# A change to a kernel

A Trainium2 kernel in Tile for eight cores. Each change is traced through the code before it is run; then its result is given, and at the end why.

## The inputs

From the reference program:

~~~python
D_MODEL = 2048
BATCH = 1
SEQ = 256
DEPTH = 2
D_MIX = D_MODEL
N_GROUPS = 4
GROUP_W = D_MIX // N_GROUPS
HEAD_DIM = 128
N_HEADS = GROUP_W // HEAD_DIM
DIFF_QK_DIM = HEAD_DIM // 2
MOBA_BLOCK = 256
MOBA_TOPK = 3
MOBA_Q_CHUNK = 64
GLA_DK = HEAD_DIM // 2
GLA_DV = HEAD_DIM
GLA_RANK = 16
GLA_TAU = 16.0
GLA_CHUNK = 64
Q_BLOCK = 128
ROPE_THETA = 500000.0
ROPE_FRACTION = 4
RMS_EPS = 1e-6
FOX_F_BIAS_CENTER = 3.0
SEGMENTS = (
    ("fox_q", GROUP_W), ("fox_k", GROUP_W), ("fox_v", GROUP_W),
    ("fox_f", N_HEADS), ("fox_g", GROUP_W),
    ("diff_q", GROUP_W), ("diff_k", GROUP_W), ("diff_v", GROUP_W), ("diff_g", GROUP_W),
    ("moba_q", GROUP_W), ("moba_k", GROUP_W), ("moba_v", GROUP_W), ("moba_g", GROUP_W),
    ("gla_q", N_HEADS * GLA_DK), ("gla_k", N_HEADS * GLA_DK), ("gla_v", N_HEADS * GLA_DV),
    ("gla_a", GLA_RANK), ("gla_g", GROUP_W),
)
D_IN = sum(w for _, w in SEGMENTS)
kernel_name = "hymba_fox_diff_moba_gla_block"
def setup_float32(seed: int = 0) -> dict:
    key = jax.random.key(0)
    ks = jax.random.split(key, 11)
    f32 = jnp.float32
    nrm = jax.random.normal
    x = nrm(ks[0], (BATCH, SEQ, D_MODEL), f32)
    norm_g = 1.0 + 0.02 * nrm(ks[1], (DEPTH, D_MODEL), f32)
    w_in = nrm(ks[2], (DEPTH, D_MODEL, D_IN), f32) * D_MODEL ** -0.5
    fox_fb = FOX_F_BIAS_CENTER + 0.1 * nrm(ks[3], (DEPTH, N_HEADS), f32)
    diff_lam = 0.1 * nrm(ks[4], (DEPTH, 4, DIFF_QK_DIM), f32)
    diff_norm_g = 1.0 + 0.02 * nrm(ks[5], (DEPTH, HEAD_DIM), f32)
    gla_wa2 = nrm(ks[6], (DEPTH, GLA_RANK, N_HEADS * GLA_DK), f32) * GLA_RANK ** -0.5
    gla_ba = 0.1 * nrm(ks[7], (DEPTH, N_HEADS * GLA_DK), f32)
    gla_norm_g = 1.0 + 0.02 * nrm(ks[8], (DEPTH, GLA_DV), f32)
    w_out = nrm(ks[9], (DEPTH, D_MIX, D_MODEL), f32) * D_MIX ** -0.5
    final_norm_g = 1.0 + 0.02 * nrm(ks[10], (D_MODEL,), f32)
    return {"x": x, "norm_g": norm_g, "w_in": w_in, "fox_fb": fox_fb, "diff_lam": diff_lam,
            "diff_norm_g": diff_norm_g, "gla_wa2": gla_wa2, "gla_ba": gla_ba,
            "gla_norm_g": gla_norm_g, "w_out": w_out, "final_norm_g": final_norm_g}
def setup_float32(seed=0):
    import zlib
    import numpy as np
    out = dict(_drawn_inputs(seed))
    spreads = {}
    factors = {'fox_fb': 54.248,
     'diff_norm_g': 8.0,
     'gla_ba': 3.264,
     'gla_norm_g': 7.087,
     'final_norm_g': 8.205}
    for name, (base, spread) in spreads.items():
        noise = np.random.default_rng([zlib.crc32(name.encode()), seed]).standard_normal(out[name].shape)
        drawn = base * np.exp(spread * noise) if base else spread * noise
        out[name] = jnp.asarray(drawn.astype(out[name].dtype))
    for name, factor in factors.items():
        out[name] = (out[name] * factor).astype(out[name].dtype)
    return out
def setup_inputs():
    return {k: jnp.asarray(v).astype(jnp.bfloat16) for k, v in setup_float32(0).items()}
~~~

## The kernel

This version passes the check below. Parts that the changes do not touch are left out, as marked.

~~~python
import math
import numpy as np
import concourse.bass as bass
from concourse import mybir
AF = mybir.ActivationFunctionType
OP = mybir.AluOpType
AX = mybir.AxisListType
BF = mybir.dt.bfloat16
F32 = mybir.dt.float32
D = 2048
SEQ = 256
EPS = 1e-6
NEG = -1e30
SIG_FLOOR = -44.0
DIFF, FOX, MOBA, GLA = range(4)
SLOT_ROWS = (2, 3, 0, 1, 4, 5, 6, 7)
def input_shard_spec():
    return {}
def _bf16(a):
    import ml_dtypes
    return np.ascontiguousarray(a).astype(ml_dtypes.bfloat16)
def _rope_tables(width, rot, groups):
# ... lines 23 to 29 left out
    for g in range(groups):
# ... lines 31 to 35 left out
        for i in range(half):
            r[o + half + i, o + i] = 1.0
            r[o + i, o + half + i] = 1.0
    return c, s, r
def kernel(tc, ins, outs):
    nc = tc.nc
# ... lines 42 to 48 left out
    mc, ms, mr = _rope_tables(128, 32, 1)
# ... lines 50 to 58 left out
    with tc.sbuf_pool(name="per", bufs=1) as per, tc.sbuf_pool(name="wk", bufs=1) as wk, \
            tc.sbuf_pool(name="wk2", bufs=2) as wk2, tc.psum_pool(name="pp", bufs=8) as pp, \
            tc.manual_schedule(engines={mybir.EngineType.PE, mybir.EngineType.Activation, mybir.EngineType.DVE, mybir.EngineType.SP}):
        def P(shape, dt, name):
            return per.tile(shape, dt, name=name, tag=name)
        def W(shape, dt, name):
            return wk.tile(shape, dt, name=name, tag=name)
        def W2(shape, dt, name):
            return wk2.tile(shape, dt, name=name, tag=name)
        def PS():
            return pp.tile([128, 512], F32, name="bank", tag="bank")
        def PSB():
            return pp.tile([128, 1024], BF, name="bank", tag="bank")
        warm = P([128, 512], BF, "warm")
        nc.vector.memset(warm[:], 0.0)
        ones_b = P([128, 128], BF, "ones_b")
# ... lines 75 to 77 left out
        epst = P([128, 1], F32, "epst")
# ... lines 79 to 82 left out
        ident = P([128, 128], BF, "ident")
# ... lines 84 to 104 left out
        nc.scalar.preload_act_table_set("natural_log_exp_and_others")
        def keep_warm(n, width=512):
            ps = PS()
            for _ in range(n):
                nc.tensor.matmul(ps[:, 0:width], lhsT=warm[:, 0:128], rhs=warm[:, 0:width], start=True, stop=True)
# ... lines 110 to 112 left out
        def load_w(l, seg, p):
            src, n = segs[seg]
            rows = w_in[l, :, :].rearrange("(two k p) c -> p k two c", p=128, two=2) if l == 0 else w_in[l, :, :].rearrange("(k two p) c -> p k two c", p=128, two=2)
            return nc.sync.dma_start(out=wt[l][seg, p][:], in_=rows[:, :, p, bass.ds(src, n)])
        def load_wo(l, p):
            return nc.sync.dma_start(out=wo[l][p][:], in_=w_out[l, :, :].rearrange("(k two p) c -> p k two c", p=128, two=2)[:, :, p, bass.ds(pid * 256, 256)])
# ... lines 119 to 139 left out
        par2 = P([8, 128], BF, "par2")
# ... lines 141 to 144 left out
        lamt = P([128, 2, 4, 64], BF, "lamt")
        nc.gpsimd.dma_start(out=lamt[:], in_=ins["diff_lam"][:, :, :].partition_broadcast(128))
        fbt = P([128, 2, 2], BF, "fbt")
# ... lines 148 to 180 left out
        def x_squares(hf):
            for i in range(2 * hf, 2 * hf + 2):
                nc.scalar.activation(junk[:, 0, :], xs[i][:, 0, :], AF.Square, accum_out=ssp[:, 0, i:i + 1])
                nc.vector.scalar_tensor_tensor(junk[:, 1, :], xs[i][:, 1, :], 1.0, xs[i][:, 1, :], OP.mult, OP.mult, accum_out=ssp[:, 1, i:i + 1])
            if hf == 1:
                nc.vector.tensor_reduce(ss0[:], ssp[:], AX.X, OP.add)
        x_half(0)
        x_squares(0)
        def rstd_of(dst, src, n):
            tmp = W2(list(dst.shape), F32, f"rs_ln{dst.shape[1]}")
            nc.scalar.activation(tmp[:], src, AF.Ln, bias=epst[0:dst.shape[0], :], scale=1.0 / n)
            nc.scalar.activation(dst, tmp[:], AF.Exp, scale=-0.5)
        rst = P([128, 2], F32, "rst")
        rbc = P([128, SEQ], F32, "rbc")
        csr = P([128, 2, SEQ], BF, "csr")
        dgr = P([128, 2, 128], F32, "rs_diag")
        def row_stats(ss):
            rstd_of(rst[:], ss, D)
            for a in range(2):
                nc.vector.tensor_scalar(dgr[:, a, :], ident_f[:], rst[:, a:a + 1], None, OP.mult)
        def row_bcast():
            ps = PS()
            nc.tensor.matmul(ps[:, 0:256], lhsT=ones_f[:, 0:128], rhs=dgr[:].rearrange("p a b -> p (a b)"), start=True, stop=True)
            return ps
        def rope_tab():
            nc.vector.tensor_tensor(csr[:], typt[:].rearrange("p (a b) -> p a b", a=2), rbc[:].unsqueeze(1).to_broadcast([128, 2, SEQ]), OP.mult)
        lam = P([128, 2], F32, "lam")
        lp = P([128, 2, 2, 64], F32, "lp")
        lsum = P([128, 4], F32, "lsum")
        fb = P([128, 2, 2], F32, "fb")
        parx = P([128, 8], F32, "parx")
        ng = P([128, 4], F32, "ng")
        def params():
            nc.vector.tensor_copy(fb[:], fbt[:])
            nc.vector.tensor_tensor(lp[:], lamt[:, :, 0::2, :], lamt[:, :, 1::2, :], OP.mult)
            nc.vector.tensor_reduce(lsum[:], lp[:].rearrange("p a b c -> p (a b) c"), AX.X, OP.add)
            nc.scalar.activation(lsum[:], lsum[:], AF.Exp)
            pst = PSB()
            nc.tensor.transpose(pst[:, 0:8], par2[:], ident[0:8, 0:8])
            nc.vector.tensor_copy(parx[:], pst[:, 0:8])
            for l in range(2):
                li = 0.8 - 0.6 * math.exp(-0.3 * l)
                nc.vector.tensor_tensor(lam[:, l:l + 1], lsum[:, 2 * l + 1:2 * l + 2], lsum[:, 2 * l:2 * l + 1], OP.subtract)
                nc.vector.tensor_scalar(lam[:, l:l + 1], lam[:, l:l + 1], -li, None, OP.add)
                nc.vector.tensor_scalar(ng[:, l:l + 1], parx[:, 2 + l:3 + l], 1.0 - li, None, OP.mult)
            nc.vector.tensor_copy(ng[:, 2:4], parx[:, 4:6])
        mix = [[P([128, SEQ], BF, f"mix{l}{h}") for h in range(2)] for l in range(2)]
        def layer(l, xt):
            w = wt[l]
            rb2 = rbc[:].unsqueeze(1).to_broadcast([128, 2, SEQ])
            v2 = lambda ap: ap.rearrange("p (a b) -> p a b", a=2)
            first = l == 0
            def proj(s, n=2, ps=None, ph=(0, 1)):
                ps = PS() if ps is None else ps
                for p in ph:
                    for h in range(n):
                        for i in range(8):
                            nc.tensor.matmul(ps[:, h * 256:(h + 1) * 256], lhsT=w[s, p][:, i, h * 128:(h + 1) * 128], rhs=xt(i, p),
                                             start=(p == 0 and i == 0 and h == 0), stop=(p == 1 and i == 7), skip_group_check=True)
                return ps
            def proj_h(s, h, ps=None, ph=(0, 1)):
                ps = PS() if ps is None else ps
                for p in ph:
                    for i in range(8):
                        nc.tensor.matmul(ps[:, 0:256], lhsT=w[s, p][:, i, h * 128:(h + 1) * 128], rhs=xt(i, p), start=(p == 0 and i == 0), stop=(p == 1 and i == 7))
                return ps
            pq_ = proj("q", ph=(0,))
            if first:
                x_half(1)
                x_squares(1)
            proj("q", ps=pq_, ph=(1,))
            row_stats((ss0 if first else ss1)[:])
            pk_ = proj("k", ph=(0,))
            rps = row_bcast()
            if first:
                params()
            proj("k", ps=pk_, ph=(1,))
            def proj_e(n):
                ps = PS()
                for p in range(2):
                    for a in range(2):
                        for i in range(8):
                            nc.tensor.matmul(ps[:, a * 16:a * 16 + n], lhsT=xt(i, p)[:, a * 128:(a + 1) * 128], rhs=w["e", p][:, i, 0:n],
                                             start=(p == 0 and i == 0 and a == 0), stop=(p == 1 and i == 7), skip_group_check=True)
                return ps
            def proj_v(a, ps=None, ph=(0, 1)):
                ps = PS() if ps is None else ps
                for p in ph:
                    for i in range(8):
                        nc.tensor.matmul(ps[:, 0:256], lhsT=xt(i, p)[:, a * 128:(a + 1) * 128], rhs=w["v", p][:, i, :], start=(p == 0 and i == 0), stop=(p == 1 and i == 7))
                return ps
            def evac_v(ps, a):
                va = W([128, 256], BF, f"vs{a}")
                nc.vector.tensor_scalar(va[:], ps[:, 0:256], rst[:, a:a + 1], None, OP.mult)
                return va
            def gate_g(ps, h):
                g = W([128, SEQ], BF, f"g{h}")
                nc.vector.tensor_tensor(g[:], ps[:, 0:256], rbc[:], OP.mult)
                gc = W([128, SEQ], BF, f"gc{h}")
                nc.vector.tensor_scalar(gc[:], g[:], SIG_FLOOR, None, OP.max)
                return g, gc
            def gate_s(gg, h):
                s = W([128, SEQ], F32, f"gs{h}")
                nc.scalar.activation(s[:], gg[1][:], AF.Exp, scale=-1.0)
                nc.scalar.activation(s[:], s[:], AF.Ln, bias=1.0)
                nc.scalar.activation(gg[1][:], s[:], AF.Exp, scale=-1.0)
            def gate_m(gg, h, ngc):
                gt = W([128, SEQ], BF, f"gate{h}")
                if ngc is not None:
                    nc.vector.scalar_tensor_tensor(gt[:], gg[0][:], ngc, gg[1][:], OP.mult, OP.mult)
                else:
                    nc.vector.tensor_tensor(gt[:], gg[0][:], gg[1][:], OP.mult)
                return gt
            def pv(vs, pt, h):
                o = PS()
                nc.tensor.matmul(o[:, 0:256], lhsT=vs[0][:, h * 128:(h + 1) * 128], rhs=pt[:, 0:256], start=True, stop=False)
                nc.tensor.matmul(o[:, 128:256], lhsT=vs[1][:, h * 128:(h + 1) * 128], rhs=pt[:, 256:384], start=False, stop=True)
                return o
            def mean_sq(o):
                sq = W2([128, SEQ], BF, "sq")
                nc.scalar.activation(sq[:], o[:, 0:256], AF.Square)
                m = PS()
                nc.tensor.matmul(m[:, 0:256], lhsT=ones_b[:], rhs=sq[:], start=True, stop=True)
                return m
            def inv_rms(m):
                r = W2([128, SEQ], BF, "rn")
                rstd_of(r[:], m[:, 0:256], 128)
                return r
            def rope_raw(ps, scale):
                raw = W2([128, 512], BF, "raw")
                nc.scalar.activation(raw[:], ps[:], AF.Copy, scale=scale)
                return raw
            def rope_apply(raw, name):
                pr = PS()
                nc.tensor.matmul(pr[:], lhsT=rot, rhs=raw[:], start=True, stop=True)
                t1 = W2([128, 2, SEQ], BF, "t1")
                t2 = W2([128, 2, SEQ], BF, "t2")
                nc.vector.tensor_tensor(t1[:], v2(raw[:]), csr[:, 0, :].unsqueeze(1).to_broadcast([128, 2, SEQ]), OP.mult)
                nc.vector.tensor_tensor(t2[:], v2(pr[:]), csr[:, 1, :].unsqueeze(1).to_broadcast([128, 2, SEQ]), OP.mult)
                q = W([128, 2, SEQ], BF, name)
                nc.vector.tensor_tensor(q[:], t1[:], t2[:], OP.add)
                return q
            def scores(pairs, bias):
                ss = [PS() for _ in pairs]
                for s in ss:
                    nc.tensor.matmul(s[:, 0:128], lhsT=ident[:], rhs=mask, start=True, stop=False, skip_group_check=True)
                    nc.tensor.matmul(s[:, 256:384], lhsT=ident[:], rhs=mask, start=False, stop=False, skip_group_check=True)
                for s, (qh, kh) in zip(ss, pairs):
                    nc.tensor.matmul(s[:, 0:128], lhsT=qh[:, 0:128], rhs=kh[:, 0:128], start=False, stop=bias is None, skip_group_check=True)
                    nc.tensor.matmul(s[:, 128:384], lhsT=qh[:, 128:256], rhs=kh[:, 0:256], start=False, stop=bias is None, skip_group_check=True)
                if bias is not None:
                    for i, s in enumerate(ss):
                        nc.tensor.matmul(s[:, 0:128], lhsT=bias[0][i], rhs=bias[1][:, 0:128], start=False, stop=True, skip_group_check=True)
                        nc.tensor.matmul(s[:, 128:384], lhsT=bias[0][i], rhs=bias[1], start=False, stop=True, skip_group_check=True)
                return ss
            def negmax(s, tag):
                nm = W([128, 2], F32, f"nm{tag}")
                nc.vector.tensor_reduce(nm[:, 0:1], s[:, 0:128], AX.X, OP.max, negate=True)
                nc.vector.tensor_reduce(nm[:, 1:2], s[:, 128:384], AX.X, OP.max, negate=True)
                return nm
            def expo(s, nm, tag):
                p = W([128, 384], BF, f"p{tag}")
                sm = W([128, 2], F32, f"sm{tag}")
                nc.scalar.activation(p[:, 0:128], s[:, 0:128], AF.Exp, bias=nm[:, 0:1], accum_out=sm[:, 0:1])
                nc.scalar.activation(p[:, 128:384], s[:, 128:384], AF.Exp, bias=nm[:, 1:2], accum_out=sm[:, 1:2])
                return p, sm
            def diag(sm, tag, neglam=None):
                rs = W([128, 2], F32, f"rs{tag}")
                nc.vector.reciprocal(rs[:], sm[:])
                dg = W([128, 2, 128], BF, f"dg{tag}")
                for a in range(2):
                    if neglam is None:
                        nc.vector.tensor_scalar(dg[:, a, :], ident[:], rs[:, a:a + 1], None, OP.mult)
                    else:
                        nc.vector.tensor_scalar(dg[:, a, :], ident[:], rs[:, a:a + 1], neglam, OP.mult, OP.mult)
                return dg
            def transposed(pairs, h):
                ps = PS()
                for blk, (lo, a) in enumerate(((0, 0), (128, 1), (256, 1))):
                    for i, (p, dg) in enumerate(pairs):
                        nc.tensor.matmul(ps[:, blk * 128:(blk + 1) * 128], lhsT=p[:, lo:lo + 128], rhs=dg[:, a, :], start=(i == 0), stop=(i == len(pairs) - 1))
                pt = W([128, 384], BF, f"pt{h}")
                nc.scalar.activation(pt[:], ps[:, 0:384], AF.Copy)
                return pt
            for arm in tc.Switch(typ, 4):
                nc.vector.tensor_copy(rbc[:], rps[:, 0:256])
                if arm == GLA:
                    aps_ = proj_e(16)
                    ab = W([128, 2, 16], BF, "ab")
                    for a in range(2):
                        nc.vector.tensor_scalar(ab[:, a, :], aps_[:, a * 16:(a + 1) * 16], rst[:, a:a + 1], None, OP.mult)
                    aps = PSB()
                    for a in range(2):
                        nc.tensor.transpose(aps[0:16, a * 128:(a + 1) * 128], ab[:, a, :], ident[:])
                    aT = W([16, SEQ], BF, "aT")
                    nc.vector.tensor_copy(aT[:], aps[0:16, 0:256])
                    lps = PS()
                    nc.tensor.matmul(lps[:, 0:256], lhsT=wa2[:, l, :], rhs=aT[:], start=True, stop=True)
                    z = W([128, SEQ], F32, "gz")
                    nc.vector.tensor_scalar(z[:], lps[:, 0:256], parx[:, 6 + l:7 + l], None, OP.add)
                    za = W([128, SEQ], F32, "gza")
                    nc.scalar.activation(za[:], z[:], AF.Abs)
                    nc.scalar.activation(za[:], za[:], AF.Exp, scale=-1.0)
                    nc.scalar.activation(za[:], za[:], AF.Ln, bias=1.0)
                    qs = W([128, SEQ], F32, "gq")
                    nc.vector.scalar_tensor_tensor(qs[:], pq_[:, 0:256], 64 ** -0.5, rbc[:], OP.mult, OP.mult)
                    ks = W([128, SEQ], F32, "gk")
                    nc.vector.tensor_tensor(ks[:], pk_[:, 0:256], rbc[:], OP.mult)
                    g0 = proj_h("g", 0)
                    ls = W([128, SEQ], F32, "gls")
                    nc.vector.scalar_tensor_tensor(ls[:], z[:], 0.0, za[:], OP.min, OP.subtract)
                    cu = W([128, SEQ], F32, "gcu")
                    nc.vector.tensor_tensor_scan(cu[:], ones_f[:], ls[:], 0.0, OP.mult, OP.add)
                    dq = W([128, SEQ], F32, "gdq")
                    dk = W([128, 768], F32, "gdk")
                    kt = W([128, 768], BF, "gkt")
                    offs = (0, 128, 256, 512)
                    for b in range(4):
                        n = 128 if b < 2 else 256
                        rf = cu[:, 64 * b + 31:64 * b + 32]
                        nc.vector.tensor_scalar(dq[:, 64 * b:64 * b + 64], cu[:, 64 * b:64 * b + 64], rf, 1280.0, OP.subtract, OP.min)
                        nc.vector.tensor_scalar(dk[:, offs[b]:offs[b] + n], cu[:, 0:n], rf, -1280.0, OP.subtract, OP.max)
                    nc.scalar.activation(dq[:], dq[:], AF.Exp, scale=1.0 / 16.0)
                    nc.scalar.activation(dk[:], dk[:], AF.Exp, scale=-1.0 / 16.0)
                    gg0 = gate_g(g0, 0)
                    qt = W([128, SEQ], BF, "gqt")
                    nc.vector.tensor_tensor(qt[:], qs[:], dq[:], OP.mult)
                    nc.vector.tensor_tensor(v2(kt[:, 0:256]), v2(dk[:, 0:256]), ks[:, 0:128].unsqueeze(1).to_broadcast([128, 2, 128]), OP.mult)
                    nc.vector.tensor_tensor(v2(kt[:, 256:768]), v2(dk[:, 256:768]), ks[:].unsqueeze(1).to_broadcast([128, 2, 256]), OP.mult)
                    gate_s(gg0, 0)
                    vp0 = proj_v(0)
                    vs = [evac_v(vp0, 0)]
                    vp1 = proj_v(1)
                    vs.append(evac_v(vp1, 1))
                    g1 = proj_h("g", 1, ph=(0,))
                    tri16 = typt[:, 0:128].bitcast(mybir.dt.int32)
                    pts, sps = [], []
                    for h in range(2):
                        r = slice(64 * h, 64 * h + 64)
                        s = PS()
                        for b in range(4):
                            nc.tensor.matmul(s[:, 64 * b:64 * b + 64], lhsT=kt[r, offs[b]:offs[b] + 128], rhs=qt[r, 64 * b:64 * b + 64], start=True, stop=True)
                            if b >= 2:
                                c0 = 256 + 64 * (b - 2)
                                nc.tensor.matmul(s[:, c0:c0 + 64], lhsT=kt[r, offs[b] + 128:offs[b] + 256], rhs=qt[r, 64 * b:64 * b + 64], start=True, stop=True)
                        sps.append(s)
                    proj_h("g", 1, g1, ph=(1,))
                    for h, s in enumerate(sps):
                        pt = W([128, 384], BF, f"pt{h}")
                        nc.gpsimd.memset(pt[:], 0.0)
                        nc.vector.copy_predicated(pt[:, 0:128], tri16, s[:, 0:128])
                        nc.scalar.activation(pt[:, 128:256], s[:, 128:256], AF.Copy)
                        nc.vector.copy_predicated(pt[:, 256:384], tri16, s[:, 256:384])
                        pts.append(pt)
                    ngc = ng[:, 2 + l:3 + l]
                    gt0 = gate_m(gg0, 0, ngc)
                    os_ = [pv(vs, pts[h], h) for h in range(2)]
                    ms = [mean_sq(o) for o in os_]
                    keep_warm(6)
                    gg1 = gate_g(g1, 1)
                    tmp0 = W([128, SEQ], BF, "onum0")
                    nc.vector.tensor_tensor(tmp0[:], os_[0][:, 0:256], gt0[:], OP.mult)
                    r0 = inv_rms(ms[0])
                    nc.vector.tensor_tensor(mix[l][0][:], tmp0[:], r0[:], OP.mult)
                    gate_s(gg1, 1)
                    r1 = inv_rms(ms[1])
                    tmp1 = W([128, SEQ], BF, "onum1")
                    nc.vector.tensor_tensor(tmp1[:], os_[1][:, 0:256], r1[:], OP.mult)
                    gt1 = gate_m(gg1, 1, ngc)
                    nc.vector.tensor_tensor(mix[l][1][:], tmp1[:], gt1[:], OP.mult)
                    continue
                bias = None
                if arm == FOX:
                    fps = proj_e(2)
                    q = W([128, 2, SEQ], BF, "qs")
                    nc.vector.scalar_tensor_tensor(q[:], v2(pq_[:]), 128 ** -0.5, rb2, OP.mult, OP.mult)
                    z = W([128, 2, 2], F32, "z")
                    for a in range(2):
                        nc.vector.scalar_tensor_tensor(z[:, a, :], fps[:, a * 16:a * 16 + 2], rst[:, a:a + 1], fb[:, l, :], OP.mult, OP.add)
                    k = W([128, 2, SEQ], BF, "ks")
                    nc.vector.tensor_tensor(k[:], v2(pk_[:]), rb2, OP.mult)
                    za = W([128, 2, 2], F32, "za")
                    nc.scalar.activation(za[:], z[:], AF.Abs)
                    nc.scalar.activation(za[:], za[:], AF.Exp, scale=-1.0)
                    nc.scalar.activation(za[:], za[:], AF.Ln, bias=1.0)
                    lf = W([128, 2, 2], F32, "lf")
                    nc.vector.scalar_tensor_tensor(lf[:], z[:], 0.0, za[:], OP.min, OP.subtract)
                    g0 = proj_h("g", 0)
                    cps = PS()
                    for a in range(2):
                        nc.tensor.matmul(cps[0:2, 0:256], lhsT=lf[:, a, :], rhs=typt[:, a * 256:(a + 1) * 256], start=(a == 0), stop=(a == 1))
                    cn = W([2, 256], F32, "cn")
                    nc.vector.tensor_scalar(cn[:], cps[0:2, 0:256], -1.0, None, OP.mult)
                    bias = ([selt[:, h, :] for h in range(2)], cn[:])
                    vp0 = proj_v(0, ph=(0,))
                else:
                    rope_tab()
                    rq = rope_raw(pq_, 64 ** -0.5 if arm == DIFF else 128 ** -0.5)
                    rk = rope_raw(pk_, 1.0)
                    g0 = proj_h("g", 0, ph=(0,))
                    q = rope_apply(rq, "qs")
                    k = rope_apply(rk, "ks")
                    proj_h("g", 0, g0, ph=(1,))
                    vp0 = proj_v(0, ph=(0,))
                gg0 = gate_g(g0, 0)
                gate_s(gg0, 0)
                if arm == DIFF:
                    prs = [(q[64 * j:64 * j + 64, h, :], k[64 * j:64 * j + 64, h, :]) for h in range(2) for j in range(2)]
                    tags = ("00", "01", "10", "11")
                else:
                    prs = [(q[:, h, :], k[:, h, :]) for h in range(2)]
                    tags = ("0", "1")
                sc = scores(prs, bias)
                proj_v(0, vp0, ph=(1,))
                nl = lam[:, l:l + 1]
                vs, pts = [], []
                nms = [negmax(s, t) for s, t in zip(sc, tags)]
                pr = [expo(s, m, t) for s, m, t in zip(sc, nms, tags)]
                vs.append(evac_v(vp0, 0))
                def dia(i):
                    return diag(pr[i][1], tags[i], nl if arm == DIFF and i % 2 else None)
                ngc = ng[:, l:l + 1] if arm == DIFF else None
                if arm == DIFF:
                    dgs = [dia(0), dia(1)]
                    vp1 = proj_v(1)
                    pts.append(transposed([(pr[0][0], dgs[0]), (pr[1][0], dgs[1])], 0))
                    dgs += [dia(2), dia(3)]
                    vs.append(evac_v(vp1, 1))
                    g1 = proj_h("g", 1, ph=(0,))
                    pts.append(transposed([(pr[2][0], dgs[2]), (pr[3][0], dgs[3])], 1))
                    os_ = [pv(vs, pts[0], 0)]
                    proj_h("g", 1, g1, ph=(1,))
                    os_.append(pv(vs, pts[1], 1))
                    ms = [mean_sq(o) for o in os_]
                    keep_warm(6)
                    gt0 = gate_m(gg0, 0, ngc)
                    tmp0 = W([128, SEQ], BF, "onum0")
                    nc.vector.tensor_tensor(tmp0[:], os_[0][:, 0:256], gt0[:], OP.mult)
                    r0 = inv_rms(ms[0])
                    gg1 = gate_g(g1, 1)
                    nc.vector.tensor_tensor(mix[l][0][:], tmp0[:], r0[:], OP.mult)
                    gate_s(gg1, 1)
                    r1 = inv_rms(ms[1])
                    gt1 = gate_m(gg1, 1, ngc)
                    tmp1 = W([128, SEQ], BF, "onum1")
                    nc.vector.tensor_tensor(tmp1[:], os_[1][:, 0:256], gt1[:], OP.mult)
                    nc.vector.tensor_tensor(mix[l][1][:], tmp1[:], r1[:], OP.mult)
                else:
                    dgs = [dia(0), dia(1)]
                    vp1 = proj_v(1)
                    vs.append(evac_v(vp1, 1))
                    gt0 = gate_m(gg0, 0, ngc)
                    g1 = proj_h("g", 1, ph=(0,))
                    for h in range(2):
                        pts.append(transposed([(pr[h][0], dgs[h])], h))
                    o0 = pv(vs, pts[0], 0)
                    nc.vector.tensor_tensor(mix[l][0][:], o0[:, 0:256], gt0[:], OP.mult)
                    proj_h("g", 1, g1, ph=(1,))
                    o1 = pv(vs, pts[1], 1)
                    keep_warm(6)
                    gg1 = gate_g(g1, 1)
                    gate_s(gg1, 1)
                    gt1 = gate_m(gg1, 1, None)
                    nc.vector.tensor_tensor(mix[l][1][:], o1[:, 0:256], gt1[:], OP.mult)
        groups = [list(range(8))]
        SYNC = mybir.DependencyInfo(mybir.DependencyClass.Sync, mybir.DependencyReason.DATA)
        def after(load, trig):
            tc.add_manual_dep(load.ins, trig.ins.name, SYNC, reason="weights behind the exchange")
        def gather_mix(l):
            ma = [per.tile([128, 8, SEQ], BF, name=f"mall{l}{h}", tag=f"mall{h}") for h in range(2)]
            with tc.collective(replica_groups=groups, shared_outs=[m[:] for m in ma], sems=2) as cc:
                for h in range(2):
                    inc = cc.remote_dma_broadcast_einops(ma[h][:], mix[l][h][:], remote_sem=cc.sems[h], repeat="R p f -> S p R f")
                trig = cc.last_trigger
                for h in range(2):
                    cc.wait_inc(cc.sems[h], inc, acquire=[ma[h][:]])
            return ma, trig
        layer(0, lambda i, p: xT[4 * p + i // 2][:, i % 2, :])
        ma, trig = gather_mix(0)
# ... lines 560 to 565 left out
        with tc.collective(replica_groups=groups, shared_outs=[xall[0][:], xall[1][:], ssall[:]], sems=3) as cc:
            pos = [PS() for m in range(2)]
            for m in range(2):
                for a in range(2):
# ... lines 570 to 598 left out
        ma, _ = gather_mix(1)
# ... lines 600 to 631 left out
~~~

## The check

Each version is built for the chip and then run in the instruction-level simulator with its race detector on. The run must end, and the outputs must be finite and agree with the reference within bounds. A version can fail by a data race, a semaphore race, a deadlock, NaN or inf, wrong values, a read of memory that it has not written, or a refusal by the build. The simulator fills memory that was never written with NaN and refuses most reads of bytes that still belong to an earlier tile. Tile gives a tile its slot at its first write; tiles of one tag take their slots in the order in which the code first writes them, while other ready work may be reordered; a deadlock over slots is found when the kernel is built.

## Change 1, to the kernel above

~~~diff
--- before.py
+++ after.py
@@ -12,6 +12,7 @@
 EPS = 1e-6
 NEG = -1e30
 SIG_FLOOR = -44.0
+LOGSIG_FLOOR = -80.0
 DIFF, FOX, MOBA, GLA = range(4)
 SLOT_ROWS = (2, 3, 0, 1, 4, 5, 6, 7)
 def input_shard_spec():
@@ -210,20 +211,25 @@
         fb = P([128, 2, 2], F32, "fb")
         parx = P([128, 8], F32, "parx")
         ng = P([128, 4], F32, "ng")
-        def params():
-            nc.vector.tensor_copy(fb[:], fbt[:])
-            nc.vector.tensor_tensor(lp[:], lamt[:, :, 0::2, :], lamt[:, :, 1::2, :], OP.mult)
-            nc.vector.tensor_reduce(lsum[:], lp[:].rearrange("p a b c -> p (a b) c"), AX.X, OP.add)
-            nc.scalar.activation(lsum[:], lsum[:], AF.Exp)
+        def params_t():
             pst = PSB()
             nc.tensor.transpose(pst[:, 0:8], par2[:], ident[0:8, 0:8])
+            return pst
+        def params(arm, pst):
             nc.vector.tensor_copy(parx[:], pst[:, 0:8])
-            for l in range(2):
-                li = 0.8 - 0.6 * math.exp(-0.3 * l)
-                nc.vector.tensor_tensor(lam[:, l:l + 1], lsum[:, 2 * l + 1:2 * l + 2], lsum[:, 2 * l:2 * l + 1], OP.subtract)
-                nc.vector.tensor_scalar(lam[:, l:l + 1], lam[:, l:l + 1], -li, None, OP.add)
-                nc.vector.tensor_scalar(ng[:, l:l + 1], parx[:, 2 + l:3 + l], 1.0 - li, None, OP.mult)
-            nc.vector.tensor_copy(ng[:, 2:4], parx[:, 4:6])
+            if arm == FOX:
+                nc.vector.tensor_copy(fb[:], fbt[:])
+            if arm == GLA:
+                nc.vector.tensor_copy(ng[:, 2:4], parx[:, 4:6])
+            if arm == DIFF:
+                nc.vector.tensor_tensor(lp[:], lamt[:, :, 0::2, :], lamt[:, :, 1::2, :], OP.mult)
+                nc.vector.tensor_reduce(lsum[:], lp[:].rearrange("p a b c -> p (a b) c"), AX.X, OP.add)
+                nc.scalar.activation(lsum[:], lsum[:], AF.Exp)
+                for l in range(2):
+                    li = 0.8 - 0.6 * math.exp(-0.3 * l)
+                    nc.vector.tensor_tensor(lam[:, l:l + 1], lsum[:, 2 * l + 1:2 * l + 2], lsum[:, 2 * l:2 * l + 1], OP.subtract)
+                    nc.vector.tensor_scalar(lam[:, l:l + 1], lam[:, l:l + 1], -li, None, OP.add)
+                    nc.vector.tensor_scalar(ng[:, l:l + 1], parx[:, 2 + l:3 + l], 1.0 - li, None, OP.mult)
         mix = [[P([128, SEQ], BF, f"mix{l}{h}") for h in range(2)] for l in range(2)]
         def layer(l, xt):
             w = wt[l]
@@ -253,7 +259,7 @@
             pk_ = proj("k", ph=(0,))
             rps = row_bcast()
             if first:
-                params()
+                ppt = params_t()
             proj("k", ps=pk_, ph=(1,))
             def proj_e(n):
                 ps = PS()
@@ -269,6 +275,17 @@
                     for i in range(8):
                         nc.tensor.matmul(ps[:, 0:256], lhsT=xt(i, p)[:, a * 128:(a + 1) * 128], rhs=w["v", p][:, i, :], start=(p == 0 and i == 0), stop=(p == 1 and i == 7))
                 return ps
+            def steps(s, h, ps):
+                for p in range(2):
+                    for i in range(8):
+                        if s == "v":
+                            nc.tensor.matmul(ps[:, 0:256], lhsT=xt(i, p)[:, h * 128:(h + 1) * 128], rhs=w["v", p][:, i, :], start=(p == 0 and i == 0), stop=(p == 1 and i == 7))
+                        else:
+                            nc.tensor.matmul(ps[:, 0:256], lhsT=w[s, p][:, i, h * 128:(h + 1) * 128], rhs=xt(i, p), start=(p == 0 and i == 0), stop=(p == 1 and i == 7))
+                        yield
+            def go(it, n=16):
+                for _, _ in zip(range(n), it):
+                    pass
             def evac_v(ps, a):
                 va = W([128, 256], BF, f"vs{a}")
                 nc.vector.tensor_scalar(va[:], ps[:, 0:256], rst[:, a:a + 1], None, OP.mult)
@@ -306,6 +323,36 @@
                 r = W2([128, SEQ], BF, "rn")
                 rstd_of(r[:], m[:, 0:256], 128)
                 return r
+            def tail_normed(vs, pts, gt0, g1, sg1, ngc, n):
+                o0 = pv(vs, pts[0], 0)
+                sq0, sq1 = (W2([128, SEQ], BF, "sq") for _ in range(2))
+                nc.scalar.activation(sq0[:], o0[:, 0:256], AF.Square)
+                go(sg1, n)
+                o1 = pv(vs, pts[1], 1)
+                nc.scalar.activation(sq1[:], o1[:, 0:256], AF.Square)
+                m0, m1 = PS(), PS()
+                nc.tensor.matmul(m0[:, 0:256], lhsT=ones_b[:], rhs=sq0[:], start=True, stop=True)
+                go(sg1)
+                nc.tensor.matmul(m1[:, 0:256], lhsT=ones_b[:], rhs=sq1[:], start=True, stop=True)
+                keep_warm(6)
+                t0, t1 = (W2([128, SEQ], F32, "rs_ln256") for _ in range(2))
+                r0, r1 = (W2([128, SEQ], BF, "rn") for _ in range(2))
+                s1 = W([128, SEQ], F32, "gs1")
+                tmp0 = W([128, SEQ], BF, "onum0")
+                nc.vector.tensor_tensor(tmp0[:], o0[:, 0:256], gt0[:], OP.mult)
+                nc.scalar.activation(t0[:], m0[:, 0:256], AF.Ln, bias=epst[:], scale=1.0 / 128)
+                g, gc = gate_g(g1, 1)
+                nc.scalar.activation(r0[:], t0[:], AF.Exp, scale=-0.5)
+                nc.scalar.activation(t1[:], m1[:, 0:256], AF.Ln, bias=epst[:], scale=1.0 / 128)
+                nc.scalar.activation(s1[:], gc[:], AF.Exp, scale=-1.0)
+                nc.scalar.activation(r1[:], t1[:], AF.Exp, scale=-0.5)
+                nc.scalar.activation(s1[:], s1[:], AF.Ln, bias=1.0)
+                nc.vector.tensor_tensor(mix[l][0][:], tmp0[:], r0[:], OP.mult)
+                tmp1 = W([128, SEQ], BF, "onum1")
+                nc.vector.scalar_tensor_tensor(tmp1[:], o1[:, 0:256], ngc, g[:], OP.mult, OP.mult)
+                nc.scalar.activation(gc[:], s1[:], AF.Exp, scale=-1.0)
+                nc.vector.tensor_tensor(tmp1[:], tmp1[:], r1[:], OP.mult)
+                nc.vector.tensor_tensor(mix[l][1][:], tmp1[:], gc[:], OP.mult)
             def rope_raw(ps, scale):
                 raw = W2([128, 512], BF, "raw")
                 nc.scalar.activation(raw[:], ps[:], AF.Copy, scale=scale)
@@ -363,56 +410,68 @@
                 nc.scalar.activation(pt[:], ps[:, 0:384], AF.Copy)
                 return pt
             for arm in tc.Switch(typ, 4):
+                if first and arm == DIFF:
+                    params(arm, ppt)
                 nc.vector.tensor_copy(rbc[:], rps[:, 0:256])
+                if first and arm != DIFF:
+                    params(arm, ppt)
                 if arm == GLA:
+                    keep_warm(2)
                     aps_ = proj_e(16)
+                    qs = W([128, SEQ], F32, "gq")
+                    nc.vector.scalar_tensor_tensor(qs[:], pq_[:, 0:256], 64 ** -0.5, rbc[:], OP.mult, OP.mult)
                     ab = W([128, 2, 16], BF, "ab")
                     for a in range(2):
                         nc.vector.tensor_scalar(ab[:, a, :], aps_[:, a * 16:(a + 1) * 16], rst[:, a:a + 1], None, OP.mult)
+                    g0, g1, vp0, vp1 = PS(), PS(), PS(), PS()
+                    sg0, sg1, sv0, sv1 = steps("g", 0, g0), steps("g", 1, g1), steps("v", 0, vp0), steps("v", 1, vp1)
+                    go(sg0, 5)
                     aps = PSB()
                     for a in range(2):
                         nc.tensor.transpose(aps[0:16, a * 128:(a + 1) * 128], ab[:, a, :], ident[:])
                     aT = W([16, SEQ], BF, "aT")
                     nc.vector.tensor_copy(aT[:], aps[0:16, 0:256])
+                    ks = W([128, SEQ], F32, "gk")
+                    nc.vector.tensor_tensor(ks[:], pk_[:, 0:256], rbc[:], OP.mult)
+                    go(sg0, 4)
                     lps = PS()
                     nc.tensor.matmul(lps[:, 0:256], lhsT=wa2[:, l, :], rhs=aT[:], start=True, stop=True)
+                    go(sg0)
+                    go(sv0)
+                    zc = W([128, SEQ], F32, "gza")
+                    nc.vector.tensor_scalar(zc[:], lps[:, 0:256], parx[:, 6 + l:7 + l], LOGSIG_FLOOR, OP.add, OP.max)
                     z = W([128, SEQ], F32, "gz")
                     nc.vector.tensor_scalar(z[:], lps[:, 0:256], parx[:, 6 + l:7 + l], None, OP.add)
-                    za = W([128, SEQ], F32, "gza")
-                    nc.scalar.activation(za[:], z[:], AF.Abs)
-                    nc.scalar.activation(za[:], za[:], AF.Exp, scale=-1.0)
-                    nc.scalar.activation(za[:], za[:], AF.Ln, bias=1.0)
-                    qs = W([128, SEQ], F32, "gq")
-                    nc.vector.scalar_tensor_tensor(qs[:], pq_[:, 0:256], 64 ** -0.5, rbc[:], OP.mult, OP.mult)
-                    ks = W([128, SEQ], F32, "gk")
-                    nc.vector.tensor_tensor(ks[:], pk_[:, 0:256], rbc[:], OP.mult)
-                    g0 = proj_h("g", 0)
+                    nc.scalar.activation(zc[:], zc[:], AF.Exp, scale=-1.0)
+                    nc.scalar.activation(zc[:], zc[:], AF.Ln, bias=1.0)
                     ls = W([128, SEQ], F32, "gls")
-                    nc.vector.scalar_tensor_tensor(ls[:], z[:], 0.0, za[:], OP.min, OP.subtract)
+                    nc.vector.scalar_tensor_tensor(ls[:], zc[:], -1.0, z[:], OP.mult, OP.min)
                     cu = W([128, SEQ], F32, "gcu")
                     nc.vector.tensor_tensor_scan(cu[:], ones_f[:], ls[:], 0.0, OP.mult, OP.add)
                     dq = W([128, SEQ], F32, "gdq")
                     dk = W([128, 768], F32, "gdk")
                     kt = W([128, 768], BF, "gkt")
                     offs = (0, 128, 256, 512)
+                    refs = [cu[:, 64 * b + 31:64 * b + 32] for b in range(4)]
+                    def key_shift(b):
+                        n = 128 if b < 2 else 256
+                        nc.vector.tensor_scalar(dk[:, offs[b]:offs[b] + n], cu[:, 0:n], refs[b], -1280.0, OP.subtract, OP.max)
                     for b in range(4):
-                        n = 128 if b < 2 else 256
-                        rf = cu[:, 64 * b + 31:64 * b + 32]
-                        nc.vector.tensor_scalar(dq[:, 64 * b:64 * b + 64], cu[:, 64 * b:64 * b + 64], rf, 1280.0, OP.subtract, OP.min)
-                        nc.vector.tensor_scalar(dk[:, offs[b]:offs[b] + n], cu[:, 0:n], rf, -1280.0, OP.subtract, OP.max)
+                        nc.vector.tensor_scalar(dq[:, 64 * b:64 * b + 64], cu[:, 64 * b:64 * b + 64], refs[b], 1280.0, OP.subtract, OP.min)
                     nc.scalar.activation(dq[:], dq[:], AF.Exp, scale=1.0 / 16.0)
-                    nc.scalar.activation(dk[:], dk[:], AF.Exp, scale=-1.0 / 16.0)
-                    gg0 = gate_g(g0, 0)
+                    key_shift(0)
+                    key_shift(1)
+                    nc.scalar.activation(dk[:, 0:256], dk[:, 0:256], AF.Exp, scale=-1.0 / 16.0)
+                    key_shift(2)
+                    key_shift(3)
+                    nc.scalar.activation(dk[:, 256:768], dk[:, 256:768], AF.Exp, scale=-1.0 / 16.0)
                     qt = W([128, SEQ], BF, "gqt")
                     nc.vector.tensor_tensor(qt[:], qs[:], dq[:], OP.mult)
                     nc.vector.tensor_tensor(v2(kt[:, 0:256]), v2(dk[:, 0:256]), ks[:, 0:128].unsqueeze(1).to_broadcast([128, 2, 128]), OP.mult)
                     nc.vector.tensor_tensor(v2(kt[:, 256:768]), v2(dk[:, 256:768]), ks[:].unsqueeze(1).to_broadcast([128, 2, 256]), OP.mult)
+                    gg0 = gate_g(g0, 0)
                     gate_s(gg0, 0)
-                    vp0 = proj_v(0)
                     vs = [evac_v(vp0, 0)]
-                    vp1 = proj_v(1)
-                    vs.append(evac_v(vp1, 1))
-                    g1 = proj_h("g", 1, ph=(0,))
                     tri16 = typt[:, 0:128].bitcast(mybir.dt.int32)
                     pts, sps = [], []
                     for h in range(2):
@@ -424,7 +483,7 @@
                                 c0 = 256 + 64 * (b - 2)
                                 nc.tensor.matmul(s[:, c0:c0 + 64], lhsT=kt[r, offs[b] + 128:offs[b] + 256], rhs=qt[r, 64 * b:64 * b + 64], start=True, stop=True)
                         sps.append(s)
-                    proj_h("g", 1, g1, ph=(1,))
+                    go(sv1)
                     for h, s in enumerate(sps):
                         pt = W([128, 384], BF, f"pt{h}")
                         nc.gpsimd.memset(pt[:], 0.0)
@@ -434,38 +493,28 @@
                         pts.append(pt)
                     ngc = ng[:, 2 + l:3 + l]
                     gt0 = gate_m(gg0, 0, ngc)
-                    os_ = [pv(vs, pts[h], h) for h in range(2)]
-                    ms = [mean_sq(o) for o in os_]
-                    keep_warm(6)
-                    gg1 = gate_g(g1, 1)
-                    tmp0 = W([128, SEQ], BF, "onum0")
-                    nc.vector.tensor_tensor(tmp0[:], os_[0][:, 0:256], gt0[:], OP.mult)
-                    r0 = inv_rms(ms[0])
-                    nc.vector.tensor_tensor(mix[l][0][:], tmp0[:], r0[:], OP.mult)
-                    gate_s(gg1, 1)
-                    r1 = inv_rms(ms[1])
-                    tmp1 = W([128, SEQ], BF, "onum1")
-                    nc.vector.tensor_tensor(tmp1[:], os_[1][:, 0:256], r1[:], OP.mult)
-                    gt1 = gate_m(gg1, 1, ngc)
-                    nc.vector.tensor_tensor(mix[l][1][:], tmp1[:], gt1[:], OP.mult)
+                    vs.append(evac_v(vp1, 1))
+                    go(sg1, 5)
+                    tail_normed(vs, pts, gt0, g1, sg1, ngc, 4)
                     continue
                 bias = None
                 if arm == FOX:
+                    g0 = proj_h("g", 0, ph=(0,))
                     fps = proj_e(2)
                     q = W([128, 2, SEQ], BF, "qs")
                     nc.vector.scalar_tensor_tensor(q[:], v2(pq_[:]), 128 ** -0.5, rb2, OP.mult, OP.mult)
                     z = W([128, 2, 2], F32, "z")
                     for a in range(2):
                         nc.vector.scalar_tensor_tensor(z[:, a, :], fps[:, a * 16:a * 16 + 2], rst[:, a:a + 1], fb[:, l, :], OP.mult, OP.add)
+                    za = W([128, 2, 2], F32, "za")
+                    nc.vector.tensor_scalar(za[:], z[:], LOGSIG_FLOOR, None, OP.max)
                     k = W([128, 2, SEQ], BF, "ks")
                     nc.vector.tensor_tensor(k[:], v2(pk_[:]), rb2, OP.mult)
-                    za = W([128, 2, 2], F32, "za")
-                    nc.scalar.activation(za[:], z[:], AF.Abs)
                     nc.scalar.activation(za[:], za[:], AF.Exp, scale=-1.0)
                     nc.scalar.activation(za[:], za[:], AF.Ln, bias=1.0)
                     lf = W([128, 2, 2], F32, "lf")
-                    nc.vector.scalar_tensor_tensor(lf[:], z[:], 0.0, za[:], OP.min, OP.subtract)
-                    g0 = proj_h("g", 0)
+                    nc.vector.scalar_tensor_tensor(lf[:], za[:], -1.0, z[:], OP.mult, OP.min)
+                    proj_h("g", 0, g0, ph=(1,))
                     cps = PS()
                     for a in range(2):
                         nc.tensor.matmul(cps[0:2, 0:256], lhsT=lf[:, a, :], rhs=typt[:, a * 256:(a + 1) * 256], start=(a == 0), stop=(a == 1))
@@ -506,25 +555,12 @@
                     pts.append(transposed([(pr[0][0], dgs[0]), (pr[1][0], dgs[1])], 0))
                     dgs += [dia(2), dia(3)]
                     vs.append(evac_v(vp1, 1))
-                    g1 = proj_h("g", 1, ph=(0,))
+                    gt0 = gate_m(gg0, 0, ngc)
+                    g1 = PS()
+                    sg1 = steps("g", 1, g1)
+                    go(sg1, 7)
                     pts.append(transposed([(pr[2][0], dgs[2]), (pr[3][0], dgs[3])], 1))
-                    os_ = [pv(vs, pts[0], 0)]
-                    proj_h("g", 1, g1, ph=(1,))
-                    os_.append(pv(vs, pts[1], 1))
-                    ms = [mean_sq(o) for o in os_]
-                    keep_warm(6)
-                    gt0 = gate_m(gg0, 0, ngc)
-                    tmp0 = W([128, SEQ], BF, "onum0")
-                    nc.vector.tensor_tensor(tmp0[:], os_[0][:, 0:256], gt0[:], OP.mult)
-                    r0 = inv_rms(ms[0])
-                    gg1 = gate_g(g1, 1)
-                    nc.vector.tensor_tensor(mix[l][0][:], tmp0[:], r0[:], OP.mult)
-                    gate_s(gg1, 1)
-                    r1 = inv_rms(ms[1])
-                    gt1 = gate_m(gg1, 1, ngc)
-                    tmp1 = W([128, SEQ], BF, "onum1")
-                    nc.vector.tensor_tensor(tmp1[:], os_[1][:, 0:256], gt1[:], OP.mult)
-                    nc.vector.tensor_tensor(mix[l][1][:], tmp1[:], r1[:], OP.mult)
+                    tail_normed(vs, pts, gt0, g1, sg1, ngc, 4)
                 else:
                     dgs = [dia(0), dia(1)]
                     vp1 = proj_v(1)
@@ -540,8 +576,9 @@
                     keep_warm(6)
                     gg1 = gate_g(g1, 1)
                     gate_s(gg1, 1)
-                    gt1 = gate_m(gg1, 1, None)
-                    nc.vector.tensor_tensor(mix[l][1][:], o1[:, 0:256], gt1[:], OP.mult)
+                    og1 = W([128, SEQ], BF, "og1")
+                    nc.vector.tensor_tensor(og1[:], o1[:, 0:256], gg1[0][:], OP.mult)
+                    nc.vector.tensor_tensor(mix[l][1][:], og1[:], gg1[1][:], OP.mult)
         groups = [list(range(8))]
         SYNC = mybir.DependencyInfo(mybir.DependencyClass.Sync, mybir.DependencyReason.DATA)
         def after(load, trig):
~~~

### Trace

1. Hunks in diff order.
 - Constant `LOGSIG_FLOOR = -80.0`.
 - `params` splits into `params_t` (PE transpose into a "bank" tile) and `params(arm, pst)`, with `fb`, `ng` and `lam` written per arm.
 - The layer calls `ppt = params_t()` when `first`.
 - New generator `steps` and driver `go`: the same projection matmuls, yielded one at a time.
 - New `tail_normed`: tags sq, rs_ln256, rn (two slots each), gs1, onum0, onum1, g1, gc1, and banks o0, o1, m0, m1.
 - Switch head: `params` before or after the `rbc` copy.
 - GLA: reordered, with a new log-sigmoid on tags gza and gz, and `key_shift` over `dk`.
 - FOX: `g0` is split around `proj_e`, with a new log-sigmoid. DIFF: `gt0` moves up and uses the new tail. FOX/MOBA end: new tag og1.

2. Does every reader of the per-arm parameters still find written bytes? FOX reads `fb[:, l, :]`, written whole by `nc.vector.tensor_copy(fb[:], fbt[:])` under `arm == FOX`. GLA reads `parx[:, 6 + l:7 + l]` and `ng[:, 2 + l:3 + l]`; `parx` is copied in every arm, and `ng[:, 2:4]` under GLA. DIFF reads `lam[:, l:l + 1]` and `ng[:, l:l + 1]`; its loop writes l = 0 and 1. FOX and MOBA only form the slice `nl`, and `dia` passes None there. Layer 1 switches on the same `typ`, so a core takes the arm that it filled in layer 0. Covered.

3. Does the order inside `params` hold? `parx` is copied first, then `ng` scales `parx[:, 2 + l]`; `lsum` is reduced, exponentiated in place, then subtracted. Tile tracks the DVE to ACT to DVE chain. `ppt` exists only if `first`, and both uses are guarded by `first`. Each arm contains exactly one `params` call. Closed.

4. Does `go` lose or repeat a matmul? `zip(range(n), it)` draws from the range first, so an exhausted range does not advance the generator. GLA `sg0`: 5, then 4, then the last 7 (i = 1..7 of p = 1), total 16. `sv0` and `sv1`: 16 each. `sg1`: 5 in the arm, 4 in the tail, 7 after. DIFF `sg1`: 7 + 4 + 5 = 16. The start flag falls only on step 0 and stop on step 15. All sums complete before `gate_g(g1, 1)` reads them.

5. Can matmuls interleaved into the open groups clear bits of those groups? Between the pieces of `sg0` come transposes into `aps` and the matmul into `lps`; between pieces of `sg1` come o0, o1, m0 and, in DIFF, the second `transposed` bank. Each is its own "bank" tile of 2 KiB, so it fills one bank. The Trainium skill (PSUM page) confines a start's clearing to the bank and quadrants written. FOX's `fps` is likewise in a bank other than the open `g0`. No partial sum is cleared.

6. Do the eight banks suffice in GLA? Entering: pq_, pk_, rps and ppt, 4. keep_warm makes 5, aps_ 6, g0 7, aps 8 at most, even before any reader is done. DVE frees rps by the `rbc` copy, ppt by `parx`, pq_ by `qs`, aps_ by `ab`, pk_ by `ks`; none of these reads needs a later PE instruction. Later come lps, vp0, s0, s1, vp1, g1; g0, lps and vp0 are read before the predicated copies. In the tail o0, o1, m0, m1, g1 and the warm tile make 6. A stall for a slot is possible there, a cycle is not.

7. And DIFF? `scores` opens four banks with masks before any score is finished, while vp0 is half done: five banks that PE alone can complete. Add the bank of `g0`, whose reader `gate_g` needs nothing from those five. pq_ and pk_ are read by `rope_raw`, and rps and ppt by DVE at the head, all before the scores' operands exist. Freed when read, there is room: 5 or 6 of 8. If tiles created outside the Switch were held until its end, 4 + 5 = 9 would not fit, against 3 + 5 = 8 before. The printed description has a release depend on the tile's accessors; those in this arm all precede the scores. The count closes on that reading, with ppt left as the thin place.

8. Does the DIFF tail cycle? o0 needs vs[1], evacuated earlier; `go(sg1)` finishes g1 before m1. DVE takes `tmp0` (o0, gt0), then `gate_g(g1, 1)`. `t0` needs m0, `t1` needs m1, and both matmuls precede those reads. `mix[l][0]` waits for r0, which ACT issues before the remaining gate work. No engine's head waits on its own later instruction.

9. Are the two-slot tags enough? sq0 and sq1, t0 and t1, r0 and r1 are each two tiles of tags with bufs=2, first written in the order 0, 1. `rs_ln256` is the name that `rstd_of` formed for a 256-wide tile, with the same shape and F32. In the tail, gs1, g1, gc1, onum0 and onum1 each take one tile per arm. The second layer's writes wait for releases whose readers are earlier.

10. Is the new log-sigmoid right? It gives min(z, -ln(1 + exp(-max(z, -80)))). At z = 163 (FOX bias 3 × 54.248), exp(-163) is 0 in fp32, ln 1 = 0, result 0, as the old form gives. At z = 0 it is -0.693; at z = -5, about -5.007. Below -80 the min returns z. exp(80) is about 5.5e34, finite. Could Ln see that value? GLA z is a rank-16 product of unit scale plus a bias of scale about 0.33, and FOX z sits near 163, so the Ln argument stays small. No NaN or inf arises.

11. Are the GLA shifts equal to before? dq covers columns 0..255 in four pieces before its Exp. dk pieces 0 and 1 fill 0:256 before Exp of 0:256; pieces 2 and 3 fill 256:768 before theirs. Clamps are unchanged. `qt` and `kt` follow.

12. Is the tail's algebra the same? tmp1 = o1·ngc·g, then ·r1, then ·gc: the same factors with another bf16 rounding order. gc is overwritten by exp(-ln(1 + exp(-gc))) on ACT after s1 was read from it, and the last DVE product needs that write. In FOX and MOBA, og1 = o1·g, then ·sigmoid. Differences are of bf16 rounding size.

13. Are operands legal? The scalar_tensor_tensor on `o1` has one PSUM tensor input, `g` in SBUF and a [128,1] F32 `ngc`, so the rule of the Trainium skill (PSUM page) on at most one PSUM tensor input is met. `zc` uses a pointer scalar and an immediate, as `dq` does. SBUF growth is og1, 512 bytes per partition.

14. Weighing: no hunk drops a write or a matmul, and numerics agree within rounding. The riskiest new access is ppt read inside the Switch, a fourth bank carried in; `nc.vector.tensor_copy(parx[:], pst[:, 0:8])` at the head of every arm closes it, with a slot deadlock in DIFF the remaining doubt. The forecast is a pass.

Verdict before the run: it passes the check (chance of passing: 77 in 100).

### Result

The version deadlocked.

~~~text
concourse.bass_interp.DeadlockException: Deadlock detected!
Tile bank_447 (needed by I-454, InstMatmult from kernel.py::373) is waiting for a slot of tag 'bank' (without tag= or offset=, a tile's tag is its name) of pool 'pp' (bufs=8); all of that tag's slots are held by bank_269, bank_340, bank_357, bank_359, bank_427, bank_444, bank_445, bank_446.
If the tiles on a line above must be live at the same time, raise bufs= for their tag or give some of them another tag.
Core 0, ins I-455, InstMatmult from kernel.py::374 deadlocked waiting for instruction I-454, InstMatmult from kernel.py::373 to start in instruction I-455
Core 0, ins I-456, InstMatmult from kernel.py::376 deadlocked waiting for instruction I-455, InstMatmult from kernel.py::374 to start in instruction I-456
Core 0, ins I-457, InstMatmult from kernel.py::377 deadlocked waiting for instruction I-456, InstMatmult from kernel.py::376 to start in instruction I-457
Core 0, ins I-458, InstMatmult from kernel.py::376 deadlocked waiting for instruction I-457, InstMatmult from kernel.py::377 to start in instruction I-458
Core 0, ins I-459, InstMatmult from kernel.py::377 deadlocked waiting for instruction I-458, InstMatmult from kernel.py::376 to start in instruction I-459
Core 0, ins I-460, InstMatmult from kernel.py::376 deadlocked waiting for instruction I-459, InstMatmult from kernel.py::377 to start in instruction I-460
Core 0, ins I-462, InstMatmult from kernel.py::376 deadlocked waiting for instruction I-455, InstMatmult from kernel.py::374 to start in instruction I-462
Core 0, ins I-462, InstMatmult from kernel.py::376 deadlocked waiting for instruction I-454, InstMatmult from kernels/tile_own_e
~~~

## Trying a fix

On core 0, bank_447 is the fourth score bank of the DIFF arm: I-454 at line 373 is its first mask matmul. Recounting the numbering gives 269 = `pq_`, 340 = `pk_`, 357 = `rps`, 359 = `ppt`, 427 = `vp0`, and 444 to 446 = the first three scores: eight. `rope_raw` has no later PE work to wait for, yet `pq_` still holds a slot, so step 7 chose the wrong reading: banks read inside the Switch stay held there, and 4 + 5 = 9. The scores and `vp0` need PE, which is stopped. The change's `params(arm, ppt)` carried the fourth bank in. Only the `parx` copy reads it, and that copy is common to every arm, so it belongs before the Switch; the per-arm work can stay. `ppt` is the only added outer bank. The message is cut at "kernels/tile_own_e".

~~~diff
--- before.py
+++ after.py
@@ -215,7 +215,6 @@
             pst = PSB()
             nc.tensor.transpose(pst[:, 0:8], par2[:], ident[0:8, 0:8])
-            return pst
-        def params(arm, pst):
             nc.vector.tensor_copy(parx[:], pst[:, 0:8])
+        def params(arm):
             if arm == FOX:
                 nc.vector.tensor_copy(fb[:], fbt[:])
@@ -260,5 +259,5 @@
             rps = row_bcast()
             if first:
-                ppt = params_t()
+                params_t()
             proj("k", ps=pk_, ph=(1,))
             def proj_e(n):
@@ -412,8 +411,8 @@
             for arm in tc.Switch(typ, 4):
                 if first and arm == DIFF:
-                    params(arm, ppt)
+                    params(arm)
                 nc.vector.tensor_copy(rbc[:], rps[:, 0:256])
                 if first and arm != DIFF:
-                    params(arm, ppt)
+                    params(arm)
                 if arm == GLA:
                     keep_warm(2)
~~~

The transpose bank is read and released before the Switch, so three outer banks remain and DIFF's `vp0` plus four scores make eight. With five slots inside, GLA's `g0`, `vp0`, `s0`, `s1`, `vp1` fit. Both normed tails hold g1, o0, o1, m0, m1; the warm bank then waits for `tmp0`, which needs no later PE work. A fault hidden behind the deadlock in an arm or layer not yet reached is the remaining risk; a pass is likely. Chance of passing: 88 in 100.

The patched version passed the check.

The pass confirms that with the transpose bank read before `tc.Switch`, no arm deadlocks over the eight slots in either layer; the patched version was not run on a chip. The patch cures the fault. It gives up part of the change: outside DIFF, the `parx` copy no longer follows the `rbc` copy. Another place is `vp0 = proj_v(0, ph=(0,))`: started after `scores`, it would leave 4 + 4 banks in DIFF, which no run tested.

## Why change 1 failed

A bank written before `tc.Switch` and read in its arms keeps its slot until the Switch ends. That rule is read from the holders in the message, and the described If blocks, scheduled as one unit, agree with it. Before the change, `params()` read its transpose ahead of the Switch, so that slot came back and DIFF filled all eight banks with none to spare.

On a chip. The build stops while the instructions are being ordered, so no program exists and nothing reaches a chip.

The trace in hindsight. Step 7 wrote the deciding sum, "4 + 5 = 9 would not fit, against 3 + 5 = 8 before", and then closed it with "The count closes on that reading". It took the accessors in this arm for all of them, although pq_, pk_, rps and ppt are read in several arms. The exact fit at 8, and the move of a read into the Switch, should have kept the doubt open.

Step 6 rests on the same early frees. Its six tail banks become ten with four outer tiles and nine in the patched version. There the warm tile can wait for o0, which `tmp0` frees without later PE work: a stall, not a cycle, and the pass agrees. Step 14 called the `parx` copy the closing line; that copy inside the arms is what kept ppt alive. Step 13 counted og1 as SBUF growth, but in the printed code no `gate_m` call with h = 1 is left, so the tag gate1 of the same 512 bytes goes away; this has no part in the deadlock.

To carry over. When a change moves the read of a PSUM tile from before a `tc.Switch` into its arms, count that tile as held to the end of the Switch. Add it to the arm's peak of banks that PE must open before any can be drained.
